# Transformer block with mixed attention heads, gated feed-forward and split-precision matrix products

A Trainium2 kernel in Tile, and a series of changes to it. Each change is traced through the code, then its result is given.

While the program is built, Python generators are interleaved by a modelled clock driven by the tensor engine, and the order in which they call an engine is the order of that engine's instructions. Matrix products split each float32 operand into a `hi` and a `lo` part and accumulate three matmuls per 128-row block in PSUM; the up-projection forms seven block products per unit. Weights arrive mostly on `nc.sync` in `wr` and `ld` tiles (the second block of `p` and `v` is added by a DMA on `nc.gpsimd`), are split by the scalar and vector engines into `wh`/`wl` or `hi`/`lo` tiles, and results of `product` wait in PSUM slots handed out by `grab`, `take` and `give`. Entries in `ready`, `parts` and `got` hold a task back until the instructions it relies on have been issued. The right-side pools `tx`, `tp` and `tr` reuse the bytes of `xp`, and Tile adds the waits between engines and over slots.

## The inputs

The reference program's inputs, by name, type and shape:

~~~text
x: float32 [1, 512, 2048]
attn_norm: float32 [1, 2048]
w_in: float32 [1, 2048, 5376]
a_q_gain: float32 [1, 64]
a_k_gain: float32 [1, 64]
a_sinks: float32 [1, 8]
c_q_gain: float32 [1, 64]
c_k_gain: float32 [1, 64]
rel_bias_table: float32 [32, 24]
mix_out_gain: float32 [1, 2048]
w_out: float32 [1, 2048, 2048]
ffn_norm: float32 [1, 2048]
w_up: float32 [1, 2048, 11264]
conv_w: float32 [1, 3, 11264]
conv_b: float32 [1, 11264]
w_down: float32 [1, 5632, 2048]
~~~

## The kernel

This version passes the check below. Parts that the changes do not touch are left out, as marked.

~~~python
import heapq
from contextlib import ExitStack
import numpy as np
import concourse.bass as bass
import concourse.tile as tile
from concourse import mybir
F32 = mybir.dt.float32
F32R = mybir.dt.float32r
AF = mybir.ActivationFunctionType
ALU = mybir.AluOpType
PSUM = bass.MemoryType.PSUM
DRAM = bass.MemoryType.DRAM
S = 512
HS = S // 2
D = 2048
KT = D // 128
NFF = 44
EPS = 1e-6
NEG = -1e30
SM_AG, SM_FG, SM_MG, SM_G4, SM_SINK, SM_CONV, SM_N = 0, 16, 32, 48, 52, 60, 60 + 88 * 4
C_ID, C_ONE, C_MASK, C_TRI = 0, 128, 256, 384
NB = 640
PAD = 152
GAP = (8, 10, 10)
MARGIN = 0.08
ORDER = "ACACACACCCCC"
MIX_ORDER = list(range(4, 8)) + list(range(4)) + list(range(8, 16))
class Engine:
    def __init__(self, clock, engine, cost):
        self.clock, self.engine, self.cost = clock, engine, cost
        self.free = 0.0
    def __getattr__(self, name):
        issue = getattr(self.engine, name)
        def timed(out, *args, **kwargs):
            res = issue(out, *args, **kwargs)
            n = int(np.prod(out.shape[1:]))
            self.free = max(self.free, self.clock.now()) + self.cost(name, n, args)
            self.clock.end = max(self.clock.end, self.free)
            return res
        return timed
def _pe_cost(name, n, args):
    if name == "transpose":
        return 0.09
    if args[0].dtype == F32:
        return 0.01 + 4 * n / 2400
    return (0.004 + n / 2400) if n >= 256 else 0.21
def _act_cost(name, n, args):
    return 0.22 + n / 1200
def _dve_cost(name, n, args):
    if name == "reciprocal":
        return 0.2 + n / 120
    return 0.2 + n / (1900 if name in ("tensor_scalar", "tensor_copy") else 960)
def _pool_cost(name, n, args):
    return 0.2 + n / 480
class Clock:
    def __init__(self):
        self.end = 0.0
        self.dma = 0.0
        self.count = 0
        self.queue = []
    def now(self):
        return self.pe.free
    def spawn(self, task):
        heapq.heappush(self.queue, (self.now(), self.count, task))
        self.count += 1
    def run(self):
        while self.queue and self.queue[0][0] <= self.now():
            task = heapq.heappop(self.queue)[2]
            self.end = 0.0
            try:
                wait = next(task)
            except StopIteration:
                continue
            wake = self.now() + wait if wait else max(self.end + MARGIN, self.now() + 0.01)
            heapq.heappush(self.queue, (wake, self.count, task))
            self.count += 1
    def idle(self):
        self.pe.free = max(self.pe.free, self.queue[0][0]) + 0.01
        self.run()
    def drain(self):
        while self.queue:
            self.idle()
def program(tc, xT, w_in, w_out, w_up, w_down, small, table, consts, onehot, lognum, out):
# ... lines 84 to 90 left out
    def load(dst, src):
        nc.sync.dma_start(dst, src)
        clock.dma = max(clock.dma, clock.now()) + int(np.prod(dst.shape)) * 4 / 250e3
        clock.end = max(clock.end, clock.dma + 2.2)
        return clock.dma + 2.2
    def together(tasks):
        left = [len(tasks)]
        def part(task):
            yield from task
            left[0] -= 1
        for task in tasks:
            spawn(part(task))
        while left[0]:
            yield 0.1
    with ExitStack() as ctx:
        cp = ctx.enter_context(tc.tile_pool(name="cp", bufs=1))
        wp = ctx.enter_context(tc.tile_pool(name="wp", bufs=2))
        ep = ctx.enter_context(tc.tile_pool(name="ep", bufs=1, side="right"))
        xctx = ctx.enter_context(ExitStack())
        xp = xctx.enter_context(tc.tile_pool(name="xp", bufs=1, side="right"))
        ps = ctx.enter_context(tc.tile_pool(name="ps", bufs=1, space=PSUM))
        dp = ctx.enter_context(tc.tile_pool(name="dp", bufs=1, space=DRAM))
        ctx.enter_context(tc.manual_schedule())
        o_dram = dp.tile([KT, 128, S], F32, name="o_dram")
        mix_dram = dp.tile([8, 2, 128, S], F32, name="mix_dram")
        xab_dram = dp.tile([KT, 128, S], F32, name="xab_dram")
        xm_dram = dp.tile([KT, 128, S], F32, name="xm_dram")
        g_dram = dp.tile([NFF, 128, S], F32, name="g_dram")
        rb = dp.tile([24, NB], F32, name="rb")
        sm = cp.tile([128, SM_CONV], F32, name="sm")
        cst = cp.tile([128, C_TRI], F32, name="cst")
        ident = cst[:, C_ID:C_ID + 128]
        ones = cst[:, C_ONE:C_ONE + 128]
        trir = cp.tile([128, 128], F32R, name="trir")
        r1 = cp.tile([128, S], F32, name="r1")
        few = cp.tile([128, 6], F32, name="few")
        epsc, onec, gp = few[:, :1], few[:, 1:2], few[:, 2:]
        pad = cp.tile([128, PAD], F32, name="pad")
        gacc = [cp.tile([128, S], F32, name="gacc", bufs=2) for _ in range(2)]
# ... lines 130 to 138 left out
        def grab(pool, tag, n=1, dtype=F32):
            tiles = []
            for x in range(n):
                i = free[tag].pop(0)
                kind = dtype[x] if isinstance(dtype, list) else dtype
                t = pool.tile(shapes.get(tag, [128, S]), kind, name=f"{tag}{i}", bufs=1)
                held[id(t)] = tag, i, t
                tiles.append(t)
            return tiles if n > 1 else tiles[0]
        def take(pool, tag, n=1, dtype=F32):
            me = object()
            waiting[tag].append(me)
            while len(free[tag]) < n or waiting[tag][0] is not me:
                yield 0.1
            waiting[tag].pop(0)
            return grab(pool, tag, n, dtype)
        def back(slots, wait):
            yield wait
            for tag, i, _ in slots:
                free[tag].append(i)
        def give(*tiles):
            slots = [held.pop(id(t)) for t in tiles]
            spawn(back(slots, max(clock.end - clock.now(), 0.01)))
        b_units = [(10 + p, 6 + p, 14 + p) for p in range(4)]
        c_units = [(26 + p, 18 + p, 34 + p) for p in range(8)]
# ... lines 164 to 169 left out
        stream += [w_in[2 * t + i] for i in range(2) for t in tiles_in[-2:]]
        stream += [w_out[2 * m] for m in range(KT)] + [w_out[2 * m + 1] for m in range(KT)]
        stream += ["a11", "p"]
        at = {"load": 0, "split": 0, "use": 0}
        got, raws, parts = {}, {}, {}
        ready = {}
        def load_next():
            i = at["load"]
            if i < len(stream):
                if isinstance(stream[i], str):
                    arrival = fetch(0, stream[i])
                    raws[i] = got[0, stream[i]], arrival
                else:
                    piece = wp.tile([128, stream[i].shape[1]], F32, name="wr", bufs=3)
                    raws[i] = piece, load(piece, stream[i])
                at["load"] = i + 1
        def split_next():
            i = at["split"]
            if i // 2 < len(stream):
                at["split"] = i + 1
                piece, arrival = raws[i // 2]
                n = piece.shape[1] // 2
                spawn(split(piece[:, i % 2 * n:i % 2 * n + n], arrival, i))
        def split(piece, arrival, key):
            hi = wp.tile([128, piece.shape[1]], F32R, name="wh", bufs=4)
            lo = wp.tile([128, piece.shape[1]], F32R, name="wl", bufs=4)
            if arrival > clock.now():
                yield arrival - clock.now()
            scalar.copy(hi, piece)
            yield
            vector.tensor_sub(lo, piece, hi.bitcast(F32))
            parts[key] = hi, lo
            if key in range(1, 2 * len(stream), 2):
                load_next()
        def mm3(pt, hi, lo, k, act, first, last):
            c = slice(k * 128, (k + 1) * 128)
            tensor.matmul(pt, hi[:, c], act[0], start=first, stop=False)
            tensor.matmul(pt, hi[:, c], act[1], start=False, stop=False)
            tensor.matmul(pt, lo[:, c], act[0], start=False, stop=last)
        def begin():
            while not free["pj"]:
                idle()
            return grab(ps, "pj")
        def accumulate(pt, acts, ks, each=None, first=True, last=True):
            half = min(len(acts), 8) // 2
            for k in ks:
                while acts[k] not in ready:
                    idle()
                if k % half == 0:
                    while at["use"] not in parts:
                        idle()
                    hi, lo = parts.pop(at["use"])
                    at["use"] += 1
                    split_next()
                mm3(pt, hi, lo, k % half, ready[acts[k]], first and k == 0, last and k == len(acts) - 1)
                if each:
                    each(k)
                clock.run()
        def product(acts, after):
            pt = begin()
            accumulate(pt, acts, range(len(acts)))
            spawn(after(pt))
            clock.run()
        rows = ["sq"]
        def rstd(pool, ss, n):
            y, a = yield from take(pool, rows[0], 2)
            scalar.activation(y, ss, AF.Ln, bias=epsc, scale=1.0 / n)
            scalar.activation(y, y, AF.Exp, scale=-0.5)
            yield
            gpsimd.tensor_mul(a, y, y)
            yield
            vector.scalar_tensor_tensor(a, ss, n * EPS, a, op0=ALU.add, op1=ALU.mult)
            give(ss)
            vector.scalar_tensor_tensor(a, a, -3.0 * n, y, op0=ALU.add, op1=ALU.mult)
            give(y)
            return a
        def row_rstd(pool, acc, n, r, minus=None):
            ss = yield from take(ps, "c")
            tensor.matmul(ss, ones, acc, start=True, stop=True)
            yield
            a = yield from rstd(pool, ss, n)
            vector.tensor_scalar(r, a, -1.0 / (2 * n), None, op0=ALU.mult)
            if minus is not None:
                vector.tensor_scalar(minus, a, 1.0 / (2 * n), None, op0=ALU.mult)
            give(a)
        def sumsq(pool, acc, t, first):
            if first:
                scalar.activation(acc, t, AF.Square)
                return
            sq = yield from take(pool, rows[0])
            scalar.activation(sq, t, AF.Square)
            yield
            gpsimd.tensor_add(acc, acc, sq)
            give(sq)
        def pair(pool, tag, bufs):
            return [pool.tile([128, S], F32R, name=tag, bufs=bufs) for _ in range(2)]
        def scaled_split(t, gain, hi, lo):
            scalar.activation(hi, t, AF.Copy, scale=gain)
            vector.scalar_tensor_tensor(lo, t, gain, hi.bitcast(F32), op0=ALU.mult, op1=ALU.subtract)
            return hi, lo
        nc.scalar.preload_act_table_set("natural_log_exp_and_others")
        vector.memset(pad, 0.0)
        vector.memset(ep.tile([128, 120], F32, name="end"), 0.0)
        vector.memset(epsc, EPS)
        vector.memset(onec, 1.0)
        with ExitStack() as actx:
            ap = actx.enter_context(tc.tile_pool(name="ap", bufs=1))
            restr = ap.tile([128, 128], F32R, name="restr")
            bdr = ap.tile([128, 128], F32R, name="bdr")
            def strips():
                for head in strip_order:
                    g = yield from take(ap, "strip")
                    a = rb[head:head + 1, 0:1]
                    load(g, bass.AP(tensor=a.tensor, offset=a.offset, ap=[[1, 128], [1, S]]))
                    yield
                    ready["strip", head] = g
            strip_order = []
            def backwards(t):
                a = t[:, S - 1:S]
                return bass.AP(tensor=a.tensor, offset=a.offset, ap=[a.ap[0], [-1, S]])
            HALF = (slice(0, 64), slice(64, 128))
            def stacked(q, key):
                res = yield from take(ap, "st", 2, F32R)
                for h in range(2):
                    scalar.copy(res[h][HALF[h]], q[HALF[h]])
                yield
                for h in range(2):
                    vector.tensor_sub(res[h][HALF[1 - h]], q[HALF[h]], res[h][HALF[h]].bitcast(F32))
                give(q)
                yield
                ready[key] = res
# ... lines 301 to 317 left out
            def normed(gain, rev, shape, key):
                def task(pt):
                    while "r1" not in ready:
                        yield 0.1
                    q = yield from take(ap, "qs")
# ... lines 323 to 333 left out
                    ss = yield from take(ps, "c")
                    tensor.matmul(ss, bdr, hi, start=True, stop=False)
                    tensor.matmul(ss, bdr, lo, start=False, stop=True)
                    give(hi, lo)
                    yield
# ... lines 339 to 344 left out
            def scaled(scale, shape, key):
                def task(pt):
                    while "r1" not in ready:
                        yield 0.1
                    q = yield from take(ap, "qs")
                    vector.scalar_tensor_tensor(q, pt, scale, r1, op0=ALU.mult, op1=ALU.mult)
                    give(pt)
                    yield
                    yield from shape(q, key)
                return task
            def values(rev, key):
                def task(pt):
                    while "r1" not in ready:
                        yield 0.1
                    v = yield from take(ap, "qs")
# ... lines 360 to 377 left out
            def head_out(po, h, o):
                a, b = HALF[h], HALF[1 - h]
                t = yield from take(ap, "sq")
                scalar.copy(t[a], po[b])
                yield
                vector.tensor_add(o[a], po[a], t[a])
                give(t, po)
            def softmax_head(q, dup, vt, h, o, head, sinks, window):
                hh, ll = dup
                while ("strip", head) not in ready:
                    yield 0.1
                st = ready.pop(("strip", head))
# ... lines 390 to 400 left out
                def logits(i, off, n):
                    pt = yield from take(ps, "s")
                    w = max(n, 256)
                    c0 = min(128 * (3 - i), 256)
                    qb = q[:, i * 128:(i + 1) * 128]
                    tensor.matmul(pt[:, :w], qb, hh[:, c0:c0 + w], start=True, stop=False)
                    tensor.matmul(pt[:, :w], qb, ll[:, c0:c0 + w], start=False, stop=True)
                    vector.tensor_tensor_reduce(sc[:, off:off + n], pt[:, w - n:w], st[:, :n], 1.0, -3e38,
                                                   ALU.add, ALU.max, mx[:, i:i + 1])
                    give(pt)
                    yield
# ... lines 412 to 436 left out
                gpsimd.memset(pl[:, pad].bitcast(F32), 0.0)
                def place(t, i, n):
                    if window:
                        base, step = ((0, 128), (128, 128), (384, 128), (640, 256))[i]
                    else:
                        base, step = 128 * i, 384
                    b = t[:, base:base + 1]
                    return bass.AP(tensor=b.tensor, offset=b.offset, ap=[b.ap[0], [step, n // 128], [1, 128]])
# ... lines 445 to 474 left out
            BLK = [(0, 0, 512, 0), (1, 128, 384, 512), (2, 256, 256, 896), (3, 384, 128, 1152)]
            WIDE = [(0, 512, 0), (128, 384, 512), (256, 256, 896), (256, 256, 1408)]
# ... lines 477 to 558 left out
            left = {0: 4, 1: 4, 2: 8}
            def run_head(need, make, h, m, g, first):
                if h == 0:
                    outs[m] = yield from take(ap, "o")
# ... lines 563 to 581 left out
            def starter():
                while heads:
                    if running["n"] < 3 and clock.now() - running["last"] >= GAP[heads[0][4]] and \
                            all(k in ready for k in heads[0][0]):
                        running["n"] += 1
                        running["last"] = clock.now()
                        spawn(run_head(*heads.pop(0)))
                    yield 0.3
            def soft(head, sinks, window):
                def make(q, dup, vt, h, o):
                    return softmax_head(q[h], dup[h], vt, h, o, head, sinks, window)
                return make
            def stick(q, k, vt, h, o):
                return stick_head(q[h], k[h], vt, h, o)
# ... lines 596 to 630 left out
            def load_first(k):
                xs[k] = ap.tile([128, S], F32, name=f"st{k % 9}", bufs=1)
                load(xs[k], xT[k])
                if k == 0:
                    load(sm, small[:, :SM_CONV])
                if k % 2 == 0:
                    raw = wp.tile([128, 768], F32, name="wr", bufs=3)
                    for i, t in enumerate(b_units[0]):
                        c = k % 8 * 128
                        arrival = load(raw[:, 256 * i:256 * i + 256], w_in[2 * t + k // 8][:, c:c + 256])
                    fw[k] = raw, arrival
            def split_first(k):
                if k % 2 == 0:
                    for c in (0, 384):
                        spawn(split(fw[k][0][:, c:c + 384], fw[k][1], ("first", k, c)))
                    clock.run()
                ready[xg[k]] = scaled_split(xs[k], sm[:, SM_AG + k:SM_AG + k + 1], *pair(xp, "x", 32))
# ... lines 648 to 651 left out
            for c in (0, 384):
                hi = wp.tile([128, 384], F32R, name="wh", bufs=4)
                lo = wp.tile([128, 384], F32R, name="wl", bufs=4)
                for c1 in ((0, 256), (256, 384)) if c == 0 else ((0, 128), (128, 384)):
                    c1 = slice(*c1)
                    scalar.copy(hi[:, c1], raw[:, c:c + 384][:, c1])
                    vector.tensor_sub(lo[:, c1], raw[:, c:c + 384][:, c1], hi[:, c1].bitcast(F32))
                parts["first", 0, c] = hi, lo
            for k in range(KT):
                if k + 6 < KT:
                    load_first(k + 6)
                elif k + 6 == KT:
                    load(cst, consts[:, :C_TRI])
                if k + 1 < KT:
                    split_first(k + 1)
                for i in range(3):
                    c = 2 * i + k % 2
                    key = "first", k - k % 2, c // 3 * 384
                    while key not in parts:
                        idle()
                    mm3(first[i], *parts[key], c % 3, ready[xg[k]], k == 0, k == KT - 1)
                squares.append(sumsq(ap, acc, xs[k], k == 0))
                spawn(squares[-1])
# ... lines 675 to 683 left out
            def bias_vectors():
# ... lines 685 to 687 left out
                tb = ap.tile([32, 24], F32, name="tb")
# ... lines 689 to 691 left out
                for c0 in (0, 512):
                    c1 = min(c0 + 512, NB)
                    pb = yield from take(ps, "c")
                    tensor.matmul(pb[:24, :c1 - c0], tb, oh[:, c0:c1], start=True, stop=True)
                    vector.tensor_add(ln[:, c0:c1], pb[:24, :c1 - c0], ln[:, c0:c1])
                    give(pb)
# ... lines 698 to 702 left out
            def matrices():
                sq = yield from take(ap, "sq")
                tri = sq[:, :384]
                load(tri, consts[:, C_TRI:C_TRI + 384])
                yield
                scalar.copy(trir, tri[:, :128])
                scalar.copy(bdr, tri[:, 128:256])
                scalar.copy(restr, tri[:, 256:])
                give(sq)
                for c in range(4):
                    vector.tensor_scalar(gp[:, c:c + 1], sm[:, SM_G4 + c:SM_G4 + c + 1],
                                            -1.0 / 128 * (0.125 if c % 2 == 0 else 1.0), None, op0=ALU.mult)
            def start():
                while any(t.gi_frame for t in squares):
                    yield 0.1
                yield from row_rstd(ap, acc, D, r1)
                give(acc)
                ready["r1"] = r1
                spawn(scaled(1.0, stacked, ("bk", 0))(first[0]))
                yield
                spawn(scaled(0.125, doubled, ("bq", 0))(first[1]))
                yield
                spawn(values(False, ("bv", 0))(first[2]))
                yield from bias_vectors()
            spawn(start())
            spawn(matrices())
            for p in range(1, 4):
                product(xg, scaled(1.0, stacked, ("bk", p)))
                product(xg, scaled(0.125, doubled, ("bq", p)))
                product(xg, values(False, ("bv", p)))
            product(xg, normed(1, True, doubled, ("ak", 0)))
            product(xg, values(True, ("av", 0)))
            spilled = []
            def last_products(q_after, v_after):
                q, v = begin(), begin()
                accumulate(q, xg, range(8))
                accumulate(v, xg, range(8), mix_load)
                accumulate(q, xg, range(8, 16))
                spawn(q_after(q))
                accumulate(v, xg, range(8, 16))
                spawn(v_after(v))
                clock.run()
            def mix_load(k):
                spawn(reload(k, [xp.tile([128, S], F32R, name="x", bufs=32) for x in range(2)]))
            def reload(i, parts):
                while MIX_ORDER[i] not in spilled:
                    yield 0.1
                for x in range(2):
                    load(parts[x].bitcast(F32), mix_dram[i, x])
                ready["mix", MIX_ORDER[i]] = parts
            for i, (group, p) in enumerate(units):
                if group == "C":
                    product(xg, normed(3, True, doubled, ("ck", p)))
                    q_after, v_after = normed(2, False, stacked, ("cq", p)), values(True, ("cv", p))
                    if i < len(units) - 1:
                        product(xg, q_after)
# ... lines 759 to 764 left out
            def project_ab(m):
                if m + 3 < KT:
                    residual(m + 3)
                product([("mix", i) for i in MIX_ORDER[:8]], add_to(m))
            def residual(m):
                t = xp.tile([128, S], F32, name="x", bufs=32)
                load(t, xT[m])
                xn.append(t)
            def add_to(m):
                def task(pt):
                    vector.tensor_add(xn[m], pt, xn[m])
                    give(pt)
                    yield
                    load(xab_dram[m], xn[m])
                    ready["xab", m] = True
                return task
            for m in range(3):
                residual(m)
            m = 0
            while left[2]:
                if m < KT:
                    project_ab(m)
                    m += 1
                else:
                    idle()
        rows[0] = "tq"
        mctx = ctx.enter_context(ExitStack())
        mp = mctx.enter_context(tc.tile_pool(name="mp", bufs=1, reuse_waits="tile"))
        rg, acc, r2, nr2 = r1, gacc[0], gacc[2], r1
        with ExitStack() as sctx:
            sp = sctx.enter_context(tc.tile_pool(name="sp", bufs=1, reuse_waits="tile"))
            def group_rstd():
                yield from row_rstd(sp, gacc[2], D // 2, rg)
                ready["rg"] = rg
            def mix_split(m):
                t = sp.tile([128, S], F32, name="ms", bufs=8)
                load(t, o_dram[m])
                yield
                ready["mix", m] = scaled_split(t, sm[:, SM_MG + m:SM_MG + m + 1], *pair(mp, "mc", 16))
            for i in MIX_ORDER[8:]:
                spawn(mix_split(i))
            spawn(group_rstd())
            while m < KT:
                project_ab(m)
                m += 1
            while ("rg" not in ready or any(("mix", i) not in ready for i in MIX_ORDER[8:])
                   or any(("xab", i) not in ready for i in range(KT))):
                idle()
            clock.run()
        xctx.close()
        tctx = ctx.enter_context(ExitStack())
        tx = ctx.enter_context(tc.tile_pool(name="tx", bufs=1, side="right", reuse_waits="tile"))
        tp = tctx.enter_context(tc.tile_pool(name="tp", bufs=1, side="right", reuse_waits="tile"))
        tr = tctx.enter_context(tc.tile_pool(name="tr", bufs=1, side="right", reuse_waits="tile"))
        cv = tx.tile([128, SM_N - SM_CONV], F32, name="conv")
        TH = [tp.tile([128, 7 * HS], F32R, name=f"th{j}") for j in range(8)]
        TL = [tp.tile([128, 7 * HS], F32R, name=f"tl{j}") for j in range(8)]
        load(cv, small[:, SM_CONV:])
        xs2, xb, quarters = [], [], {}
        def reload_x(m):
            t = tx.tile([128, S], F32, name="xn", bufs=4)
            load(t, xab_dram[m])
            xs2.append(t)
        def low(j, t, a, b):
            vector.tensor_sub(TL[j][:, a * HS:b * HS], t, TH[j][:, a * HS:b * HS].bitcast(F32))
        def even_forms(j):
            a = xb[2 * j]
            while j > 1 and ("odd", j - 2) not in ready:
                yield 0.1
            f = quarters[j] = tr.tile([128, 4 * HS], F32, name="sm", bufs=2)
            scalar.copy(TH[j][:, :HS], a[:, :HS])
            vector.tensor_sub(f[:, :HS], a[:, :HS], a[:, HS:])
            yield
            scalar.copy(TH[j][:, 3 * HS:4 * HS], f[:, :HS])
            low(j, a[:, :HS], 0, 1)
            yield
            low(j, f[:, :HS], 3, 4)
            ready["even", j] = True
        def odd_forms(j):
            while j not in quarters:
                yield 0.1
            a, b, f = xb[2 * j], xb[2 * j + 1], quarters[j]
            q = [f[:, i * HS:(i + 1) * HS] for i in range(4)]
            vector.scalar_tensor_tensor(q[2], b[:, HS:], -1.0, q[0], op0=ALU.mult, op1=ALU.subtract)
            yield
            scalar.copy(TH[j][:, 5 * HS:6 * HS], q[2])
            scalar.copy(TH[j][:, HS:3 * HS], b)
            vector.tensor_sub(q[1], b[:, HS:], a[:, HS:])
            vector.scalar_tensor_tensor(q[3], q[2], -1.0, b[:, :HS], op0=ALU.mult, op1=ALU.subtract)
            low(j, q[2], 5, 6)
            yield
            scalar.copy(TH[j][:, 4 * HS:5 * HS], q[1])
            scalar.copy(TH[j][:, 6 * HS:], q[3])
            low(j, b, 1, 3)
            yield
            low(j, q[1], 4, 5)
            low(j, q[3], 6, 7)
            ready["odd", j] = True
        def projected(m):
            def task(pt):
                t = xs2[m]
                sq = yield from take(tx, "tq")
                vector.tensor_mul(sq, pt, rg)
                give(pt)
                vector.tensor_add(t, sq, t)
                give(sq)
                yield
                while m > 2 and ("odd", (m - 3) // 2) not in ready:
                    yield 0.1
                b = tx.tile([128, S], F32, name="xb", bufs=3)
                xb.append(b)
                scalar.activation(b, t, AF.Copy, scale=sm[:, SM_FG + m:SM_FG + m + 1])
                done = scalar.free
                load(xm_dram[m], t)
                if m + 3 < KT:
                    reload_x(m + 3)
                yield max(done - clock.now(), 0.01)
                yield from (odd_forms if m % 2 else even_forms)(m // 2)
                yield from sumsq(tx, acc, t, m == 0)
                if m == KT - 1:
                    yield
                    yield from row_rstd(tx, acc, D, r2, nr2)
                    ready["r2"] = True
            return task
        STEPS = [("a11", 0, "y"), ("p", 3, "z"), ("q", 5, "y"), ("a12", 1, "x"), ("v", 4, "y"), ("r", 2, "z"),
                 ("a22", 6, "y")]
        ops, nload = {}, [0]
        def place():
            nload[0] += 1
            if (nload[0] - 1) // 3 % 2 == 0:
                return tr.tile([128, 1024], F32, name="ld", bufs=3)
            return wp.tile([128, 1024], F32, name="wr", bufs=3)
        def fetch(u, name):
            if u > NFF or u == NFF and name not in DOWN:
                return
            t = got[u, name] = place()
            if u == NFF:
                return load(t, w_down[0][DOWN.index(name)])
            first, second = {"a11": ((0, 0), None), "a12": ((0, 1), None), "a22": ((1, 1), None),
                             "p": ((1, 0), (1, 1)), "v": ((0, 0), (1, 0))}[name]
            arrival = load(t, w_up[u, first[0], first[1]])
            if second:
                nc.gpsimd.dma_start(t, w_up[u, second[0], second[1]], accum_op=ALU.add)
                arrival += 4
            return arrival
        def add_raw(u, name, a, b):
            if u < NFF:
                first = u == 0 and name == "q"
                t = got[u, name] = place() if first else tr.tile([128, 1024], F32, name="sm", bufs=2)
                vector.tensor_add(t, got[u, a], got[u, b])
        DOWN = ["a11", "p", "a12"]
        def source(s):
            u, j = divmod(s, 7)
            if u < NFF:
                return got[u, STEPS[j][0]]
            return got[u, DOWN[j]] if s < 7 * NFF + 3 else None
        def cast(s):
            if source(s) is not None:
                hi = wq.tile([128, 1024], F32R, name="hi", bufs=4)
                lo = wq.tile([128, 1024], F32R, name="lo", bufs=4)
                ops[s] = [(hi, lo)]
                scalar.copy(hi, source(s))
        def rest(s):
            if source(s) is not None:
                hi, lo = ops[s][0]
                vector.tensor_sub(lo, source(s), hi.bitcast(F32))
        def first_sum():
            while len(raws) < len(stream):
                yield 0.1
            yield max(raws[len(stream) - 1][1] - clock.now(), 0.01)
            fetch(0, "a12")
            add_raw(0, "q", "p", "a11")
        for i in range(3):
            reload_x(i)
        spawn(first_sum())
        for i in range(KT):
            product([("mix", x) for x in MIX_ORDER[8:]], projected(i))
        mctx.close()
        wq = ctx.enter_context(tc.tile_pool(name="wq", bufs=1, reuse_waits="tile"))
        while (0, "q") not in got:
            idle()
        def second():
            cast(2)
            yield
            rest(2)
        spawn(second())
        fetch(0, "v")
        fetch(0, "a22")
        post = {}
        def row(u, kind):
            tag = "wh" if kind in ("sg", "ug", "cg") else "wl"
            t = post[u, kind] = wp.tile([128, S], F32, name=tag, bufs=4)
            return t
        def w(t, i):
            return cv[:, 4 * t + i:4 * t + i + 1]
        def taps(c, x, t):
            vector.scalar_tensor_tensor(c[:, 1:], x[:, :S - 1], w(t, 1), c[:, 1:], op0=ALU.mult, op1=ALU.add)
            vector.scalar_tensor_tensor(c[:, 2:], x[:, :S - 2], w(t, 0), c[:, 2:], op0=ALU.mult, op1=ALU.add)
        psy, psz = {}, {}
        A, B = slice(0, HS), slice(HS, S)
        def after(s):
            u, j = divmod(s, 7)
            v = u - 1
            if u < NFF and j == 1:
                scalar.copy(row(u, "sg")[:, A], psy[u][:, A])
            if u < NFF and j == 2:
                scalar.copy(row(u, "cd")[:, B], psz[u][:, B])
            if u < NFF and j == 3:
                scalar.copy(post[u, "sg"][:, B], psy[u][:, A])
            if u < NFF and j == 5:
                scalar.copy(post[u, "cd"][:, A], psy[u][:, A])
            if s == 2:
                add_raw(u, "r", "q", "a12")
            cast(s + 3)
            rest(s + 3)
            if j == 5:
                add_raw(u + 1, "q", "p", "a11")
            if j == 1 and u:
                add_raw(u, "r", "q", "a12")
            if u < NFF and j == 6:
                t = row(u, "ug")
                vector.tensor_add(t, psz[u], post[u, "sg"])
# ... lines 987 to 1006 left out
        def operands(s):
            if s < 2:
                ops[s] = []
                for _ in range(2):
                    while at["use"] not in parts:
                        idle()
                    ops[s].append(parts.pop(at["use"]))
                    at["use"] += 1
                    split_next()
            return ops.pop(s)
        GS = {}
        def gates(f):
            hi, lo = GS[f]
            load(lo.bitcast(F32), g_dram[f])
            yield
            scalar.copy(hi, lo.bitcast(F32))
            yield
            vector.tensor_sub(lo, lo.bitcast(F32), hi.bitcast(F32))
            ready["g", f] = hi, lo
        for s in range(7 * NFF):
            u, j = divmod(s, 7)
            if j == 0:
                psy[u] = ps.tile([128, S], F32, name=f"s{u % 2}", bufs=1)
                psz[u] = ps.tile([128, S], F32, name=f"s{2 + u % 2}", bufs=1)
                for name in ("a11", "p", "a12") if u else ("a11", "p"):
                    fetch(u + 1, name)
            if j == 3 and u + 1 < NFF:
                for name in ("v", "a22") if u else ("a12", "v", "a22"):
                    fetch(u + 1, name)
            while s == 2 and ("odd", 7) not in ready or s == 6 and "r2" not in ready:
                idle()
            after(s)
            if u == NFF - 3 and j < 5:
                names = [f"tq{i}" if i < 3 else "xb" if i < 6 else "xn" for i in (2 * j, 2 * j + 1)]
                GS[j] = [tx.tile([128, S], F32R, name=x, bufs={"xn": 4, "xb": 3}.get(x, 1)) for x in names]
                spawn(gates(j))
            name, form, chain = STEPS[j]
            to = {"y": psy[u][:, A], "x": psz[u][:, A], "z": psz[u][:, B]}[chain]
            pieces = operands(s)
            per = 8 // len(pieces)
            for k in range(8):
                while ("even" if form in (0, 3) else "odd", k) not in ready:
                    idle()
                hi, lo = pieces[k // per]
                c, t = slice(k % per * 128, (k % per + 1) * 128), slice(form * HS, (form + 1) * HS)
                tensor.matmul(to, hi[:, c], TH[k][:, t], start=j < 2 and k == 0, stop=False, skip_group_check=True)
                tensor.matmul(to, hi[:, c], TL[k][:, t], start=False, stop=False, skip_group_check=True)
                tensor.matmul(to, lo[:, c], TH[k][:, t], start=False, stop=k == 7, skip_group_check=True)
                if s < 3:
                    clock.run()
            clock.run()
        tctx.close()
        gq = ctx.enter_context(tc.tile_pool(name="gq", bufs=1, reuse_waits="tile"))
        wide = 6
        stream += [w_down[c][m][:, :chunks[c][1] * 128] for c in range(len(chunks)) for m in range(wide) if c or m > 2]
        stream += [w_down[c][m][:, :chunks[c][1] * 128] for m in range(wide, KT) for c in range(len(chunks))]
        for x in range(3):
            load_next()
        def summed(m):
            def task(pt):
                t = gq.tile([128, S], F32, name="xo", bufs=3)
                load(t, xm_dram[m])
                yield
                vector.tensor_add(t, pt, t)
                if id(pt) in held:
                    give(pt)
                yield
                load(out[m], t)
            return task
        sums = [ps.tile([128, S], F32, name=x, bufs=1) for x in ("s0", "s2", "po0", "c0", "s1", "s3")]
        for f in range(5, NFF - 8):
            GS[f] = [gq.tile([128, S], F32R, name=f"g{x}_{f}") for x in range(2)]
# ... lines 1079 to 1081 left out
        def first_part(m, ks):
            hi, lo = ops[7 * NFF + m][0]
            for k in ks:
                while ("g", k) not in ready:
                    idle()
                mm3(sums[m], hi, lo, k, ready["g", k], k == 0, False)
                clock.run()
# ... lines 1089 to 1100 left out
        for i, f in enumerate(range(NFF - 8, NFF)):
            t = wq.tile([128, 1024], F32R, name="hi" if i < 4 else "lo", bufs=4)
            GS[f] = [t[:, :S], t[:, S:]]
        for c, (c0, n) in enumerate(chunks):
            for m in range(wide):
                if c + 1 < len(chunks):
                    for f in range(chunks[c + 1][0], sum(chunks[c + 1])):
                        if f % 8 == m or m == 5 and f % 8 > 5:
                            spawn(gates(f))
                if c or m > 2:
                    accumulate(sums[m], [("g", f) for f in range(c0, c0 + n)], range(n), None, c == 0,
                               c == len(chunks) - 1)
                if c == len(chunks) - 1:
                    spawn(summed(m)(sums[m]))
        for m in range(wide, KT):
            pt = begin()
            for c, (c0, n) in enumerate(chunks):
# ... lines 1118 to 1142 left out
def _pieces(w):
    k, n = w.shape
    w = w.reshape(k // 1024, 8, 128, n // 128, 128).transpose(3, 0, 2, 1, 4)
    return np.ascontiguousarray(w).reshape(n // 128 * (k // 1024), 128, 1024)
def kernel(x, attn_norm, w_in, a_q_gain, a_k_gain, a_sinks, c_q_gain, c_k_gain, rel_bias_table,
# ... lines 1148 to 1157 left out
    def column(v):
        return np.asarray(v, f).reshape(-1, 128).T
    conv = np.concatenate([np.asarray(conv_w, f)[0], np.asarray(conv_b, f)], axis=0)
    conv = conv.reshape(4, 88, 128).transpose(2, 1, 0).reshape(128, 352)
    gains = np.stack([np.tile(np.asarray(g, f)[0], 2) for g in (a_q_gain, a_k_gain, c_q_gain, c_k_gain)], axis=1)
# ... lines 1163 to 1179 left out
    for name, a in arrays.items():
        a = np.ascontiguousarray(a)
        feeds[f"in_{name}_dram"] = a
        args.append(nc.dram_tensor(f"in_{name}_dram", a.shape, mybir.dt.from_np(a.dtype), kind="ExternalInput").ap())
    args.append(nc.dram_tensor("out_0_dram", (KT, 128, S), F32, kind="ExternalOutput").ap())
# ... lines 1185 to 1190 left out
~~~

## The check

Each version is built for the chip and then run in the instruction-level simulator with its race detector on. The run must end, and the outputs must be finite and agree with the reference within bounds. A version can fail by a data race (a PSUM bank conflict among them), a semaphore race, a deadlock, NaN or inf, wrong values, a read of memory that it has not written, or a refusal by the build. The simulator fills memory that was never written with NaN and refuses most reads of bytes that still belong to an earlier tile. Tile gives a tile its slot at its first write; tiles of one tag take their slots in the order in which the code first writes them, while other ready work may be reordered; a deadlock over slots is found when the kernel is built.

## Change 1, to the kernel above

~~~diff
--- before.py
+++ after.py
@@ -105,7 +105,6 @@
     with ExitStack() as ctx:
         cp = ctx.enter_context(tc.tile_pool(name="cp", bufs=1))
         wp = ctx.enter_context(tc.tile_pool(name="wp", bufs=2))
-        ep = ctx.enter_context(tc.tile_pool(name="ep", bufs=1, side="right"))
         xctx = ctx.enter_context(ExitStack())
         xp = xctx.enter_context(tc.tile_pool(name="xp", bufs=1, side="right"))
         ps = ctx.enter_context(tc.tile_pool(name="ps", bufs=1, space=PSUM))
@@ -269,7 +268,6 @@
             return hi, lo
         nc.scalar.preload_act_table_set("natural_log_exp_and_others")
         vector.memset(pad, 0.0)
-        vector.memset(ep.tile([128, 120], F32, name="end"), 0.0)
         vector.memset(epsc, EPS)
         vector.memset(onec, 1.0)
         with ExitStack() as actx:
@@ -841,8 +839,6 @@
             low(j, f[:, :HS], 3, 4)
             ready["even", j] = True
         def odd_forms(j):
-            while j not in quarters:
-                yield 0.1
             a, b, f = xb[2 * j], xb[2 * j + 1], quarters[j]
             q = [f[:, i * HS:(i + 1) * HS] for i in range(4)]
             vector.scalar_tensor_tensor(q[2], b[:, HS:], -1.0, q[0], op0=ALU.mult, op1=ALU.subtract)
@@ -869,8 +865,6 @@
                 vector.tensor_add(t, sq, t)
                 give(sq)
                 yield
-                while m > 2 and ("odd", (m - 3) // 2) not in ready:
-                    yield 0.1
                 b = tx.tile([128, S], F32, name="xb", bufs=3)
                 xb.append(b)
                 scalar.activation(b, t, AF.Copy, scale=sm[:, SM_FG + m:SM_FG + m + 1])
~~~

The change removes the `ep` pool with its `end` memset, the wait on `quarters` in `odd_forms`, and the wait on `odd` before `projected` takes an `xb` tile. Two things are to be checked: whether `even_forms` has stored `quarters[j]` whenever `odd_forms(j)` starts, and whether all reads of an `xb` tile are issued before the third tile after it is first written.

`_pe_cost` charges 24 matmuls of 0.217 µs per product, 5.2 µs. The vector engine is charged 10.8 µs per pair of products (splits, `projected`, both forms) against 10.4 on the tensor engine, so its lag grows by 0.4 µs per pair, 3 µs over eight. `projected(2j)` and `projected(2j + 1)` pass the same two sleeps one product apart, so `even_forms(j)` starts first. It stores `quarters[j]` at once unless `("odd", j - 2)` is missing. `odd_forms(j - 2)` starts four products, 20.8 µs, before `odd_forms(j)`, and its three yields cost about 1.4 + 3 + 0.08 µs each, 13.4 in all. Even with the 1.3 µs sum of `first_sum` and the heavier odd products (6.5 µs of vector work against 5.2) the total stays below 20.8, so the entry is there.

`xb` has three buffers. `xb[2j]` is last read by `vector.tensor_sub(q[1], b[:, HS:], a[:, HS:])`, one yield (4.5 µs) into `odd_forms(j)`; its successor `xb[2j + 3]` is written two products, 10.4 µs, later, less 0.65 for the activation. `xb[2j + 1]` is last read by `low(j, b, 1, 3)` after two yields, 9 µs, against three products, 15.6 µs. Reads are issued first, with the same allowance. Without `ep`, `xp` and the pools that overlay it move together by 480 bytes.

`end` had no reader.

Verdict: it passes the check.

Result: the version passed the check.

## Change 2, to the kernel above

~~~diff
--- before.py
+++ after.py
@@ -105,7 +105,6 @@
     with ExitStack() as ctx:
         cp = ctx.enter_context(tc.tile_pool(name="cp", bufs=1))
         wp = ctx.enter_context(tc.tile_pool(name="wp", bufs=2))
-        ep = ctx.enter_context(tc.tile_pool(name="ep", bufs=1, side="right"))
         xctx = ctx.enter_context(ExitStack())
         xp = xctx.enter_context(tc.tile_pool(name="xp", bufs=1, side="right"))
         ps = ctx.enter_context(tc.tile_pool(name="ps", bufs=1, space=PSUM))
@@ -269,7 +268,6 @@
             return hi, lo
         nc.scalar.preload_act_table_set("natural_log_exp_and_others")
         vector.memset(pad, 0.0)
-        vector.memset(ep.tile([128, 120], F32, name="end"), 0.0)
         vector.memset(epsc, EPS)
         vector.memset(onec, 1.0)
         with ExitStack() as actx:
@@ -829,8 +827,6 @@
             vector.tensor_sub(TL[j][:, a * HS:b * HS], t, TH[j][:, a * HS:b * HS].bitcast(F32))
         def even_forms(j):
             a = xb[2 * j]
-            while j > 1 and ("odd", j - 2) not in ready:
-                yield 0.1
             f = quarters[j] = tr.tile([128, 4 * HS], F32, name="sm", bufs=2)
             scalar.copy(TH[j][:, :HS], a[:, :HS])
             vector.tensor_sub(f[:, :HS], a[:, :HS], a[:, HS:])
~~~

The change removes the `ep` pool with its `end` memset and the wait in `even_forms` for `("odd", j - 2)`. Two things are to be checked: whether `odd_forms(j - 2)` has issued its last access to its `sm` tile before `even_forms(j)` first writes the tile that reuses the slot, and whether the shifted right-side pools overlay only earlier tiles whose accesses are all issued before.

Tag `sm` has `bufs=2`, so `quarters[j]` takes the slot of `quarters[j - 2]`, and for `j` of 0 and 1 the slots are fresh. The last access to the older tile is `low(j, q[3], 6, 7)` in `odd_forms(j - 2)`, and `ready["odd", j] = True` stands directly behind it. `even_forms(j)` is called only from `projected(2j)`. That task still holds `while m > 2 and ("odd", (m - 3) // 2) not in ready`, and for `m = 2j` the quotient is `j - 2`, while `m > 2` means `j > 1`. The condition removed is therefore already true when `even_forms(j)` starts, so every access to the older `sm` tile is issued before the new first write.

Without `ep`, `xp` and the later right-side pools all move by the same 480 bytes. `xp` is last used by the matmuls of `project_ab`, by `tensor_add` and by `load(xab_dram[m], xn[m])`. `ready["xab", m]` follows that store, and the loop before `xctx.close()` idles for all 16. Any overlay of `xp`, at any address, waits only on issued instructions, and `ap` and `sp`, whose bytes the larger new pools can also reach, were closed before. `end` had no reader.

Verdict: it passes the check.

Result: the version passed the check.

## Change 3, to the kernel above

~~~diff
--- before.py
+++ after.py
@@ -105,7 +105,6 @@
     with ExitStack() as ctx:
         cp = ctx.enter_context(tc.tile_pool(name="cp", bufs=1))
         wp = ctx.enter_context(tc.tile_pool(name="wp", bufs=2))
-        ep = ctx.enter_context(tc.tile_pool(name="ep", bufs=1, side="right"))
         xctx = ctx.enter_context(ExitStack())
         xp = xctx.enter_context(tc.tile_pool(name="xp", bufs=1, side="right"))
         ps = ctx.enter_context(tc.tile_pool(name="ps", bufs=1, space=PSUM))
@@ -269,7 +268,6 @@
             return hi, lo
         nc.scalar.preload_act_table_set("natural_log_exp_and_others")
         vector.memset(pad, 0.0)
-        vector.memset(ep.tile([128, 120], F32, name="end"), 0.0)
         vector.memset(epsc, EPS)
         vector.memset(onec, 1.0)
         with ExitStack() as actx:
~~~

The change removes the `ep` pool and the memset of its only tile, `end`, so that the other right-side pools start 120 float32 columns nearer the edge. Two things are to be checked: whether each `tx`, `tp` and `tr` tile, at its shifted address, is first written only after the overlaid `xp` tiles' last accesses, and whether later left-side pools such as `gq` wait only on accesses already issued.

`end` is 120 × 4 = 480 bytes per partition and is bound to no variable, so its memset feeds nothing. Its removal shifts `xp` and later `tx`, `tp` and `tr` by the same 480 bytes, a multiple of the 4 that float32 needs. The matmuls over `MIX_ORDER[:8]` are issued inside `project_ab`; the store `load(xab_dram[m], xn[m])` is followed by `ready["xab", m] = True`. The loop before `xctx.close()` idles until all 16 such entries exist. Every access to `xp` therefore precedes the first write of any overlaying tile, independent of which slot it meets. `ap` and `sp`, whose bytes the larger new pools can also reach, were closed before `xctx.close()`.

`gq` is opened after `tctx.close()`, which ends `tp` and `tr`. The `TH` and `TL` reads are matmuls of the loop over `7 * NFF` steps and, for `TH`, the `tensor_sub` of `low`; the writers, `low` among them, are all issued at `s == 2`, where `("odd", 7)` is awaited. The `ld` and `sm` tiles are read by `split`, `even_forms`, `odd_forms`, the accumulating DMA of `fetch`, `add_raw`, `cast` and `rest`, all before or inside that loop; the last step calls `cast(s + 3)` for `7 * NFF + 2`, the final entry of `DOWN`. Whatever bytes `gq` shares with them, it waits on issued instructions.

Verdict: it passes the check.

Result: the version passed the check.
